# A change to a kernel

A Trainium2 kernel in raw Bass. Each change is traced through the code before it is run; then its result is given, and at the end why.

## The inputs

From the reference program:

~~~python
D_MODEL = 1024
BATCH = 1
SEQ = 256
DEPTH = 2
MEM_LEN = 256
HEAD_DIM = 64
N_SELF_HEADS = 12
N_KV_HEADS_SWA = 3
N_CROSS_HEADS = 4
SWA_WINDOW = 128
BLOCK = 128
ROPE_THETA = 10000.0
D_FF = 3584
N_EXPERTS = 8
TOP_K = 2
RMS_EPS = 1e-6
N_MIXERS = 2
MAX_START = 4096
SELF_W = N_SELF_HEADS * HEAD_DIM
KV_W_SWA = N_KV_HEADS_SWA * HEAD_DIM
CROSS_W = N_CROSS_HEADS * HEAD_DIM
IN_W_SWA = SELF_W + 2 * KV_W_SWA + CROSS_W
IN_W_SB = 3 * SELF_W + CROSS_W
MIX_W = SELF_W + CROSS_W
kernel_name = "hybrid_swa_stickbreak_memx_moe"
_drawn_inputs = setup_inputs
def setup_inputs(seed: int = 0) -> dict:
    key = jax.random.key(seed)
    ks = jax.random.split(key, 32)
    f32 = jnp.float32
    def nrm(k, shape, fan_in):
        return jax.random.normal(k, shape, f32) * (fan_in ** -0.5)
    def gain(k):
        return 1.0 + 0.05 * jax.random.normal(k, (D_MODEL,), f32)
    x = jax.random.normal(ks[0], (BATCH, SEQ, D_MODEL), f32)
    mem = jax.random.normal(ks[1], (BATCH, MEM_LEN, D_MODEL), f32)
    start = jax.random.randint(ks[2], (BATCH, 1), 0, MAX_START, dtype=jnp.int32)
    positions = start + jnp.arange(SEQ, dtype=jnp.int32)[None, :]
    return {
        "x": x,
        "mem": mem,
        "positions": positions,
        "l0_attn_pre_g": gain(ks[3]),
        "l0_mem_g": gain(ks[4]),
        "l0_w_in": nrm(ks[5], (D_MODEL, IN_W_SWA), D_MODEL),
        "l0_w_mem_kv": nrm(ks[6], (D_MODEL, 2 * CROSS_W), D_MODEL),
        "l0_sinks": 0.5 * jax.random.normal(ks[7], (N_SELF_HEADS,), f32),
        "l0_w_out": nrm(ks[8], (MIX_W, D_MODEL), MIX_W),
        "l0_attn_post_g": gain(ks[9]),
        "l0_ffn_pre_g": gain(ks[10]),
        "l0_w_gate": nrm(ks[11], (D_MODEL, D_FF), D_MODEL),
        "l0_w_up": nrm(ks[12], (D_MODEL, D_FF), D_MODEL),
        "l0_w_down": nrm(ks[13], (D_FF, D_MODEL), D_FF),
        "l0_ffn_post_g": gain(ks[14]),
        "l1_attn_pre_g": gain(ks[15]),
        "l1_mem_g": gain(ks[16]),
        "l1_w_in": nrm(ks[17], (D_MODEL, IN_W_SB), D_MODEL),
        "l1_w_mem_kv": nrm(ks[18], (D_MODEL, 2 * CROSS_W), D_MODEL),
        "l1_w_out": nrm(ks[19], (MIX_W, D_MODEL), MIX_W),
        "l1_attn_post_g": gain(ks[20]),
        "l1_ffn_pre_g": gain(ks[21]),
        "l1_w_router": nrm(ks[22], (D_MODEL, N_EXPERTS), D_MODEL),
        "l1_w_gate": nrm(ks[23], (N_EXPERTS, D_MODEL, D_FF), D_MODEL),
        "l1_w_up": nrm(ks[24], (N_EXPERTS, D_MODEL, D_FF), D_MODEL),
        "l1_w_down": nrm(ks[25], (N_EXPERTS, D_FF, D_MODEL), D_FF),
        "l1_ffn_post_g": gain(ks[26]),
    }
def setup_inputs(seed=0):
    import zlib
    import numpy as np
    out = dict(_drawn_inputs(seed))
    spreads = {}
    factors = {'l1_mem_g': 8.0}
    for name, (base, spread) in spreads.items():
        noise = np.random.default_rng([zlib.crc32(name.encode()), seed]).standard_normal(out[name].shape)
        drawn = base * np.exp(spread * noise) if base else spread * noise
        out[name] = __import__('jax').numpy.asarray(drawn.astype(out[name].dtype))
    for name, factor in factors.items():
        out[name] = (out[name] * factor).astype(out[name].dtype)
    return out
~~~

## The kernel

This version passes the check below. Parts that the changes do not touch are left out, as marked.

~~~python
from contextlib import ExitStack
import concourse.bass as bass
from concourse import mybir
P = 128
D = 1024
KD = D // P
S = 256
NT = S // P
HD = 64
NH = 12
NKV = 3
NC = 4
# ... lines 13 to 15 left out
FB = 512
NB = FF // FB
CB = FB // P
NE = 8
CAP = P
MAX_JOBS = NE + NE // 2 - 1
EPS = 1e-6
# ... lines 23 to 26 left out
CUT = 3
NPC = 6 * NB
# ... lines 29 to 40 left out
I32 = mybir.dt.int32
U32 = mybir.dt.uint32
# ... lines 43 to 48 stand in the diff
class Banks:
    def __init__(self, filled, drained):
# ... lines 51 to 53 left out
    def fill(self, label, bank, j=0):
# ... lines 55 to 58 left out
    def full(self, label, j=0):
        bank, n = self.at[label]
        return self.filled[bank], n + j * TURN[bank]
    def empty(self, label, j=0):
        bank, n = self.at[label]
# ... lines 64 to 66 left out
    def empty_sem(self, label):
        return self.drained[self.at[label][0]]
def trunk(nc, t):
    with ExitStack() as ctx:
        def sb(name, shape, dt=F32):
            return ctx.enter_context(nc.sbuf_tensor(name, shape, dt))
        def sem(name):
            return ctx.enter_context(nc.semaphore(name))
# ... lines 75 to 81 left out
        hres = sb("hres", [P, NT, D])
        memb = sb("memb", [P, NT, D])
        xn = sb("xn", [P, NT, D])
        reg_a = sb("reg_a", [P, 2 * D])
        reg_b = sb("reg_b", [P, 2 * D])
        mixT = sb("mixT", [P, KD, S])
        gains = sb("gains", [P, NG, D])
        work = sb("work", [P, 5632])
        ident = sb("ident", [P, P])
# ... lines 91 to 93 left out
        before = sb("before", [P, P])
        band = sb("band", [P, 2 * P])
        clamp = sb("clamp", [P, P])
        iota_s = sb("iota_s", [P, P])
# ... lines 98 to 106 left out
        mhalf = sb("mhalf", [P, 1])
        halfpi = sb("halfpi", [P, 1])
        ssq = sb("ssq", [P, len(NORMS), NT])
        rstd = sb("rstd", [P, len(NORMS), NT])
# ... lines 111 to 120 left out
        gate2 = sb("gate2", [P, NT, 4])
        mask2 = sb("mask2", [P, NT, 2, NE])
        chosen = sb("chosen", [P, NT, NE])
        gates = sb("gates", [P, NT, NE])
        rank = sb("rank", [P, NT, NE])
# ... lines 126 to 128 left out
        slot_of = sb("slot_of", [P, NT, MAX_JOBS + 1])
# ... lines 130 to 132 left out
        psum = ctx.enter_context(nc.psum_tensor("psum", [P, 8, 512], F32))
        memT = reg_a[:, :].rearrange("p (k s) -> p k s", k=KD)
        xT = reg_b[:, :].rearrange("p (k s) -> p k s", k=KD)
        probs = reg_a[:, :].rearrange("p (u b h k) -> p u b h k", u=2, b=2, h=2)
        probsT = reg_b[:, :].rearrange("p (u b h k q) -> p u b h k q", u=2, b=2, h=2, k=2)
# ... lines 138 to 153 left out
        pick = work[:, 2560:2816].rearrange("p (t s) -> p t s", t=NT)
# ... lines 155 to 164 left out
        def bank(b, lo=0, hi=512):
            return psum[:, b, lo:hi]
# ... lines 167 to 174 left out
        gain_in = [sem(f"gain{i}_in") for i in range(NG)]
        consts = sem("consts")
        summed, rstd_ok, scaled, added = sem("summed"), sem("rstd_ok"), sem("scaled"), sem("added")
# ... lines 178 to 183 left out
        gap_ok, gexp_ok, chosen_ok, tables_ok = sem("gap_ok"), sem("gexp_ok"), sem("chosen_ok"), sem("tables_ok")
        pick_ok = sem("pick_ok")
# ... lines 186 to 188 left out
        bk = Banks(filled, drained)
# ... lines 190 to 208 left out
        FFN0 = len(loads)
# ... lines 210 to 231 left out
        def _(pe):
            n_raw = [0]
            class Block:
                def __init__(self, w=FB):
                    self.n, self.w = n_raw[0], w
                    for n in (self.n, self.n + 1):
                        pe.wait_ge(raw_full[n % RAW], 16 * (n // RAW + 1))
                    n_raw[0] += 2
                def at(self, k, lo, hi):
                    return raw_at(self.n + k // 4, 4, self.w)[:, k % 4, lo:hi]
                def done(self, label):
                    free_after[self.n] = free_after[self.n + 1] = bk.full(label)
            def begin(label, b):
                s, n = bk.fill(label, b)
                if n > 0:
# ... lines 247 to 255 stand in the diff
                        for c in range(4):
                            k = 4 * hf + c
                            ins = pe.transpose(bank(banks[2 * tt + hf], c * P, (c + 1) * P),
                                               xn[:, tt, k * P:(k + 1) * P], ident[:, :])
                        end(ins, label)
            def turned(tag, tt=None):
                for u in range(NT):
                    if tt in (None, u):
                        for hf in range(2):
                            pe.wait_ge(*bk.empty((tag, u, hf)))
            def memory_kv(layer, srcT, banks):
# ... lines 267 to 281 left out
            def rows(label, b, srcT, tt, w, lo, hi, at=0, first=True, last=True):
                if first:
                    begin(label, b)
                for k in range(KD):
                    ins = pe.matmul(bank(b, at, at + hi - lo), srcT[:, k, tt * P:(tt + 1) * P],
                                    w.at(k, lo, hi), start=(k == 0), stop=(k == KD - 1))
                if last:
                    end(ins, label)
                return ins
# ... lines 291 to 320 left out
            def weigh(u, i, nk, val, kt0):
                begin(("o", u), 6 + u % 2)
                for b in range(2):
                    pe.wait_ge(*bk.empty(("pT", u, b)))
                for s2 in range(2):
                    for b in range(2):
                        h = (0 if i < NKV else 2 * s2 + b) * HD + (i * HD if i < NKV else 0)
                        for kt in range(nk):
                            ins = pe.matmul(psum[HD * b:HD * b + HD, 6 + u % 2, s2 * P:(s2 + 1) * P],
                                            val[:, kt0 + kt, h:h + HD], probsT[:, u % 2, b, s2, kt, :],
                                            start=(kt == 0), stop=(kt == nk - 1), skip_group_check=True)
                end(ins, ("o", u))
            def attend(units):
                for s in range(len(units) + 2):
# ... lines 335 to 354 stand in the diff
            memory_kv(0, memT, (6, 7))
            turn(PRE0, "x0T", (0, 1, 2, 3))
            turned("x0T")
            w = Block()
# ... lines 359 to 372 left out
            for n, (tag, tt) in enumerate([("a", 0), ("a", 1), ("b", 0), ("b", 1)]):
# ... lines 374 to 381 left out
                if tag == "b":
                    label = ("kT", tt)
                    begin(label, 1 + tt)
                    for g in range(NKV):
                        ins = pe.transpose(bank(1 + tt, g * P, (g + 1) * P),
                                           kdup[:, tt, g, :, :].rearrange("p u c -> p (u c)"), ident[:, :])
                    end(ins, label)
            for label in [("qT", x, tt) for x in "ab" for tt in range(NT)] + \
                    [("kT", 0), ("kT", 1), ("qcT", 0), ("kmT", 0), ("vm", 0), ("vc", 0), ("vc", 1)]:
# ... lines 391 to 398 stand in the diff
                return pe.matmul(out, x[1], w[0], start=False, stop=last, skip_group_check=True)
            rot = [0]
# ... lines 401 to 427 left out
            def down(b, tt):
# ... lines 429 to 432 left out
                for half in range(2):
# ... lines 434 to 444 left out
                    if tt == NT - 1:
                        if b == NB - 1 and half == 1:
                            cut_free[m] = bk.full(("y0", tt, 1))
                        else:
                            ins.then_inc(used, 1)
# ... lines 450 to 457 stand in the diff
                    turn_hidden(b - 1, 1)
# ... lines 459 to 465 left out
            turn_hidden(NB - 1, 1)
            down(NB - 1, 0)
            down(NB - 1, 1)
            n_raw[0] = FFN0 + NPC
            turn(MEM1, "mem1T", (4, 5, 6, 7))
            turned("mem1T")
            memory_kv(1, memT, (4, 5))
            turn(PRE1, "x1T", (0, 1, 2, 3))
            turned("x1T")
            for i, b in enumerate((6, 4, 6)):
                w = Block()
# ... lines 477 to 552 left out
            def gather(labels, waits):
# ... lines 554 to 562 left out
            pe.wait_ge(pick_ok, 1)
# ... lines 564 to 571 left out
            with pe.Fori(0, n_jobs) as j:
                def jbegin(label, b):
                    pe.wait_ge(*bk.fill(label, b, j))
                def jcut(m, kind):
                    pe.wait_ge(lo_ok, NPC * j + (NPC + m + 1))
# ... lines 577 to 640 left out
                pe.wait_ge(pick_ok, j + 2)
# ... lines 642 to 656 left out
        def _(act):
            links = [0]
            def link(ins):
                links[0] += 1
                ins.then_inc(act_chain, 1)
                act.wait_ge(act_chain, links[0])
            def copy(label, out, src, scale=None):
                act.wait_ge(*bk.full(label))
                act.activation(out, src, ACT.Copy, scale=1.0 if scale is None else scale)\
                    .then_inc(bk.empty_sem(label), 1)
            def square_sum(norm, tt, out, src):
                act.activation(out, src, ACT.Square, accum_out=ssq[:, norm, tt:tt + 1]).then_inc(summed, 1)
            def drain_turned(tag, dst, banks_half=0):
                for tt in range(NT):
                    label = (tag, tt, 0)
                    copy(label, dst[:, 0:4, tt * P:(tt + 1) * P],
                         bank(bk.at[label][0]).rearrange("p (c s) -> p c s", c=4))
            def exps(u, i, layer, nk):
                act.wait_ge(max_ok, u + 1)
                for b in range(2):
                    for s2 in range(2):
                        x = probs[:, u % 2, b, s2, 0:nk * P]
                        ins = act.activation(x, x, ACT.Exp, bias=nmax[:, u, 2 * s2 + b:2 * s2 + b + 1],
                                             accum_out=psum_e[:, u, 2 * s2 + b:2 * s2 + b + 1])
                if layer == 0 and i < NKV:
                    ins = act.activation(esink[:, u, :], esink[:, u, :], ACT.Exp)
# ... lines 683 to 696 stand in the diff
                        copy(("o", u), mixT[:, c:c + 2, tt * P:(tt + 1) * P],
                             bank(6 + u % 2, 0, 256).rearrange("p (c s) -> p c s", c=2))
            def raise_part(label, out, src, j=0):
                act.wait_ge(*bk.full(label, j))
                act.activation(out, src, ACT.Copy).then_inc(part_hi, 1)
            def cut_high(m, n, round_no, free):
# ... lines 703 to 705 left out
                act.activation(w_hi[:, m % CUT, :], raw[:, n % RAW, :], ACT.Copy).then_inc(hi_ok, 1)
            def cut_high0(m):
                n = FFN0 + m
                cut_high(m, n, 16 * (n // RAW + 1), cut_free[m - CUT] if m >= CUT else None)
# ... lines 710 to 712 left out
            drain_turned("mem0T", memT)
            act.wait_ge(x_in, 16)
            for tt in range(NT):
                act.wait_ge(*bk.full(("mem0T", tt, 1)))
# ... lines 717 to 724 left out
            drain_turned("x0T", xT)
# ... lines 726 to 728 left out
            for tag in "ab":
                for tt in range(NT):
                    label = ("qT", tag, tt)
                    n = 4 if tag == "a" else 2
                    copy(label, qT[:, 0:4, tt * P:(tt + 1) * P] if tag == "a" else
# ... lines 734 to 758 stand in the diff
            for i, (kind, b, half) in enumerate(pieces):
                tt = half
                if kind == "g":
                    label = ("g0", b, tt)
                    act.wait_ge(*bk.full(label))
                    if b >= 1:
                        act.wait_ge(*bk.empty(("u0", b - 1, tt)))
                    act.activation(act0[:, tt, :], bank(bk.at[label][0]), ACT.Silu)\
                        .then_inc(bk.empty_sem(label), 1)
                if (kind == "g" and b >= 1) or (kind, b) == ("d", NB - 2):
                    hb = b - 1 if kind == "g" else NB - 1
# ... lines 770 to 781 stand in the diff
            heads(0, qT[:, 0:2, :], SCALE)
            heads(2, qT[:, 4:6, :], SCALE)
            heads(4, kT[:, 2:4, :])
            copy(("v1a", 0), v[:, 0, 0:512], bank(0))
# ... lines 786 to 789 left out
            def log_terms(p):
                for b in range(2):
                    act.wait_ge(*bk.full(("z", p, b)))
                x = soft[:, p % 2, :, :]
                if p >= 2:
                    act.wait_ge(*bk.full(("zc", p - 2, 1)))
# ... lines 796 to 798 left out
            def stick_exp(p):
                for b in range(2):
                    act.wait_ge(*bk.full(("zc", p, b)))
                if p >= 2:
                    act.wait_ge(*bk.full(("os", p - 2)))
                for b in range(2):
                    ins = act.activation(stick[:, p % 2, b, :], bank(2 * (p % 3) + b, 0, 384), ACT.Exp)
                    ins.then_inc(bk.empty_sem(("zc", p, b)), 1)
            NP = NH // 2
            for s in range(NP + 2):
                if s < NP:
                    log_terms(s)
                if 1 <= s <= NP:
                    stick_exp(s - 1)
# ... lines 813 to 823 stand in the diff
                if i >= 0:
# ... lines 825 to 835 stand in the diff
            n_jobs = act.value_load(job_i[0:1, 3:4], min_val=NE, max_val=MAX_JOBS)
            with act.Fori(0, n_jobs) as j:
                def full(label):
                    act.wait_ge(*bk.full(label, j))
                def jcopy(label, out, src):
                    full(label)
                    act.activation(out, src, ACT.Copy).then_inc(bk.empty_sem(label), 1)
                for i, (kind, b, half) in enumerate(pieces):
                    if (kind, half) == ("g", 1):
                        full(("g", b))
                        act.activation(act1[:, b % 2, :], bank(bk.at["g", b][0]), ACT.Silu)\
                            .then_inc(bk.empty_sem(("g", b)), 1)
# ... lines 848 to 862 left out
        def _(dve):
            links = [0]
            def link(ins):
                links[0] += 1
                ins.then_inc(dve_chain, 1)
                dve.wait_ge(dve_chain, links[0])
            def copy(label, out, src, scale=None):
                dve.wait_ge(*bk.full(label))
                ins = dve.tensor_copy(out, src) if scale is None else \
                    dve.tensor_scalar(out, src, scale, None, ALU.mult)
                ins.then_inc(bk.empty_sem(label), 1)
# ... lines 874 to 899 stand in the diff
                if u >= 2 and u != UNITS1[0][0] and u != UNITS1[1][0]:
                    for b in range(2):
                        dve.wait_ge(*bk.full(("pT", u - 2, b)))
                K = nk * P
                mask = band[:, 2 * P - K:2 * P]
                for b in range(2):
                    x = probs[:, u % 2, b, :, 0:K]
                    src = bank(2 * (u % 2) + b, 0, 2 * K).rearrange("p (h k) -> p h k", h=2)
# ... lines 908 to 913 left out
                    ins.then_inc(bk.empty_sem(("s", u, b)), 1)
# ... lines 915 to 924 left out
                else:
                    dve.tensor_scalar(nmax[:, u, :], nmax[:, u, :], -1.0, None, ALU.mult).then_inc(max_ok, 1)
            def normalise(u, layer, i, nk):
                dve.wait_ge(exp_ok, u + 1)
                if layer == 0 and i < NKV:
                    link(dve.tensor_tensor(psum_e[:, u, :], psum_e[:, u, :], esink[:, u, :], ALU.add))
                link(dve.reciprocal(recip[:, u, :], psum_e[:, u, :]))
                for b in range(2):
                    x = probs[:, u % 2, b, :, 0:nk * P]
                    ins = dve.tensor_tensor(x, x, recip[:, u, b:4:2].unsqueeze(2).to_broadcast((P, 2, nk * P)),
                                            ALU.mult)
# ... lines 936 to 950 stand in the diff
                dve.wait_ge(part_hi, n_part[0] if j is None else n_part[0] + 9 * j)
                dve.tensor_tensor(out, src, high.bitcast(F32), ALU.subtract).then_inc(bk.empty_sem(label), 1)
            def cut_rest(m, n, count):
                dve.wait_ge(hi_ok, count)
                dve.tensor_tensor(w_lo[:, m % CUT, :], raw[:, n % RAW, :],
                                  w_hi[:, m % CUT, :].bitcast(F32), ALU.subtract).then_inc(lo_ok, 1)
# ... lines 957 to 966 left out
            for part in (TP1, TP2, TP3):
                link(dve.scalar_tensor_tensor(out=a, in0=n, scalar=-part, in1=a, op0=ALU.mult, op1=ALU.add))
            link(dve.tensor_scalar(a, a, 3.1415925, -3.1415925, ALU.min, ALU.max))
            link(dve.tensor_scalar(n, a, -1.0, None, ALU.mult))
            dve.tensor_tensor(n, a, n, ALU.max).then_inc(angles, 1)
# ... lines 972 to 978 stand in the diff
            for half in range(2):
                dve.tensor_copy(cos2[:, :, half * H2:(half + 1) * H2], rope_s[:, 3, :, :])
            dve.tensor_scalar(sin2[:, :, 0:H2], rope_s[:, 2, :, :], -1.0, None, ALU.mult)
            link(dve.tensor_copy(sin2[:, :, H2:HD], rope_s[:, 2, :, :]))
            for n, (tag, tt) in enumerate([("a", 0), ("a", 1), ("b", 0), ("b", 1)]):
# ... lines 984 to 989 left out
                dve.wait_ge(*bk.full(label))
# ... lines 991 to 997 left out
                ins.then_inc(bk.empty_sem(label), 1)
                dve.wait_ge(*bk.empty(label))
                if n >= 2:
                    dve.wait_ge(*bk.full(("qT", "a", n - 2)))
# ... lines 1002 to 1004 left out
                if tag == "b":
                    for dup in range(2):
                        ins = dve.tensor_tensor(kdup[:, tt, :, dup, :], ra[:, 4:7, :], rb[:, 4:7, :], ALU.add)
                ins.then_inc(roped, 1)
                dve.wait_ge(roped, n + 1)
            for tt in range(NT):
# ... lines 1011 to 1028 stand in the diff
                    hb = b - 1 if kind == "g" else NB - 1
                    lower_part(("h0T", hb, tt), h_lo[:, tt, :], bank(7), h_hi[:, tt, :])
                if kind == "u":
                    label = ("u0", b, tt)
                    dve.wait_ge(*bk.empty(("g0", b, tt)))
                    dve.wait_ge(*bk.full(label))
                    dve.tensor_tensor(hid0[:, b % 2, tt, :].rearrange("p (c q) -> p q c", c=CB),
                                      act0[:, tt, :].rearrange("p (q c) -> p q c", c=CB),
                                      bank(bk.at[label][0]).rearrange("p (q c) -> p q c", c=CB),
# ... lines 1038 to 1047 stand in the diff
            heads(1, qT[:, 2:4, :], SCALE)
            heads(3, kT[:, 0:2, :])
            heads(5, kT[:, 4:6, :])
            copy(("v1a", 1), v[:, 1, 0:512], bank(1))
            copy(("v1b", 1), v[:, 1, 512:768], bank(3, 0, 256))
            def softplus(p):
                x = soft[:, p % 2, :, :]
                dve.wait_ge(soft_a, p + 1)
                for b in range(2):
                    dve.scalar_tensor_tensor(out=x[:, b, :], in0=bank(2 * (p % 3) + b, 0, 384), scalar=0.0,
                                             in1=x[:, b, :], op0=ALU.max, op1=ALU.add)\
                        .then_inc(bk.empty_sem(("z", p, b)), 1)
# ... lines 1060 to 1068 left out
            for s in range(NP + 1):
                if s < NP:
                    softplus(s)
                if s >= 1:
                    for b in range(2):
# ... lines 1074 to 1081 stand in the diff
                .then_inc(bk.empty_sem(("logits",)), 1)
            dve.wait_ge(*bk.empty(("logits",)))
# ... lines 1084 to 1088 left out
            dve.tensor_tensor(gate2[:, :, 0:1], top_v[:, :, 1:2], top_v[:, :, 0:1], ALU.subtract)\
                .then_inc(gap_ok, 1)
            dve.wait_ge(gap_ok, 1)
            link(dve.tensor_copy(top_f[:, :, :], top_i[:, :, :]))
            for tt in range(NT):
                for c in range(2):
                    ins = dve.tensor_scalar(mask2[:, tt, c, :], iota_s[:, 0:NE], top_f[:, tt, c:c + 1], None,
                                            ALU.is_equal)
# ... lines 1097 to 1123 stand in the diff
            for o in range(3):
                ins = dve.scalar_tensor_tensor(out=over_sel[:, o, :], in0=over[:, 2, :], scalar=float(o + 1),
                                               in1=over[:, 1, :], op0=ALU.is_equal, op1=ALU.mult)
            link(ins)
            for o in range(3):
                for tt in range(NT):
# ... lines 1130 to 1132 left out
                    link(dve.scalar_tensor_tensor(out=junk8[:, 0:NE], in0=gates[:, tt, :], scalar=1.0,
                                                  in1=over_sel[:, o, :], op0=ALU.mult, op1=ALU.mult,
                                                  accum_out=gate_of[:, tt, NE + o:NE + o + 1]))
                link(dve.scalar_tensor_tensor(out=junk8[:, 0:NE], in0=iota_s[:, 0:NE], scalar=1.0,
                                              in1=over_sel[:, o, :], op0=ALU.mult, op1=ALU.mult,
# ... lines 1138 to 1153 stand in the diff
            n_jobs = dve.value_load(job_i[0:1, 3:4], min_val=NE, max_val=MAX_JOBS)
            with dve.Fori(0, n_jobs) as j:
                def full(label):
                    dve.wait_ge(*bk.full(label, j))
                for i, (kind, b, half) in enumerate(pieces):
                    if (kind, half) == ("g", 1) and b >= 1:
                        lower_part(("T", b - 1), h_lo[:, (b - 1) % 2, :], bank(7), h_hi[:, (b - 1) % 2, :], j)
                    if (kind, half) == ("u", 1):
                        dve.wait_ge(*bk.empty(("g", b), j))
                        full(("u", b))
                        dve.tensor_tensor(hid1[:, b % 2, :].rearrange("p (c q) -> p q c", c=CB),
                                          act1[:, b % 2, :].rearrange("p (q c) -> p q c", c=CB),
                                          bank(bk.at["u", b][0]).rearrange("p (q c) -> p q c", c=CB),
                                          ALU.mult).then_inc(bk.empty_sem(("u", b)), 1)
                    if (kind, b, half) == ("d", 0, 0):
# ... lines 1169 to 1172 left out
                        ins.then_inc(pick_ok, 1)
                    if (kind, b, half) == ("d", NB - 2, 0):
                        lower_part(("T", NB - 1), h_lo[:, (NB - 1) % 2, :], bank(7), h_hi[:, (NB - 1) % 2, :], j)
                    if i == NPC - 1:
                        full(("y", 1))
                        dve.tensor_copy(y_sb[:, 512:1024], bank(1)).then_inc(bk.empty_sem(("y", 1)), 1)
# ... lines 1179 to 1181 left out
                for tt, hf in [(0, 0), (0, 1), (1, 0), (1, 1)]:
                    full(("back", tt, hf))
                    e = esum[:, tt, hf * 512:(hf + 1) * 512]
                    dve.scalar_tensor_tensor(out=e, in0=bank(bk.at["back", tt, hf][0]),
                                             scalar=gate_of[:, tt, bass.ds(j, 1)], in1=e, op0=ALU.mult,
                                             op1=ALU.add).then_inc(bk.empty_sem(("back", tt, hf)), 1)
            for label in [("back", tt, hf) for tt in range(NT) for hf in range(2)]:
                dve.wait_ge(*bk.empty(label, n_jobs - 1))
            dve.sem_inc(tables_ok, 1)
            for tt in range(NT):
                scale_rows(FPOST1, tt, xn[:, tt, :], esum[:, tt, :])
                dve.tensor_tensor(hres[:, tt, :], hres[:, tt, :], xn[:, tt, :], ALU.add).then_inc(added, 1)
        @block.gpsimd
        def _(pool):
            links = [0]
            def link(ins):
                links[0] += 1
                ins.then_inc(pool_chain, 1)
                pool.wait_ge(pool_chain, links[0])
            def load_gain(n):
                g = t[NORMS[n]].rearrange("(a d) -> a d", a=1).to_broadcast((P, D))
                pool.dma_start(gains[:, n % NG, :], g).then_inc(gain_in[n % NG], 16)
# ... lines 1204 to 1218 left out
            where(before, 0, ALU.is_ge, 1.0, -1, 1)
            where(band, 0, ALU.is_gt, NEG, 1, -1)
# ... lines 1221 to 1234 stand in the diff
            sp.dma_start(memb[:, :, :], t["mem"].rearrange("a (t p) d -> p (a t) d", p=P)).then_inc(mem_in, 16)
            sp.dma_start(hres[:, :, :], t["x"].rearrange("a (t p) d -> p (a t) d", p=P)).then_inc(x_in, 16)
# ... lines 1237 to 1241 left out
            def load(n, src):
                _, c, w = src.shape
                sp.dma_start(raw_at(n, c, w), src).then_inc(raw_full[n % RAW], 16)
# ... lines 1245 to 1250 left out
            def expert_load(e, m, free):
                kind, b, half = pieces[m]
                sp.wait_ge(*free)
                if (kind, b, half) == ("d", 0, 0):
                    sp.sem_inc(sp_step, 1)
                if kind == "d":
                    w = t["l1_w_down"][bass.ds(e, 1), b * FB:(b + 1) * FB, :]
                    src = w.rearrange("e (p c) n -> p (e c) n", c=CB)[:, 2 * half:2 * half + 2, :]
                else:
                    w = t["l1_w_gate" if kind == "g" else "l1_w_up"]
                    src = w[bass.ds(e, 1), 4 * half * P:4 * (half + 1) * P, b * FB:(b + 1) * FB]\
# ... lines 1262 to 1283 left out
            for tt in range(NT):
                sp.wait_ge(added, 6 + tt + 1)
                sp.dma_start(t["out"][0, tt * P:(tt + 1) * P, :], hres[:, tt, :]).then_inc(stored, 16)
# ... lines 1287 to 1305 left out
~~~

## The check

Each version is built for the chip and then run in the instruction-level simulator with its race detector on. The run must end, and the outputs must be finite and agree with the reference within bounds. A version can fail by a data race, a semaphore race, a deadlock, NaN or inf, wrong values, a read of memory that it has not written, or a refusal by the build. The simulator fills memory that was never written with NaN and refuses most reads of bytes that still belong to an earlier tile. The race detector takes semaphore waits and drains, with what follows from them, as order. Queue order serves between TensorE's matmuls and transposes, except in the row-tile case below; on another engine it does not order a compute instruction's write after an earlier compute instruction's read, whatever the distance. It also counts as data races, when nothing orders them, two engines on one PSUM bank and 32-partition quadrant, reads included; two matmuls from different row tiles of one tiling mode into one bank and quadrant; and two Pool instructions in which different Q7 cores both read or both write the same 16 partitions, the cores being counted from each operand's start partition. A wait on an engine's compute instruction covers its earlier compute instructions. Most reads of SBUF or PSUM bytes last written under another tensor's name are refused, padding included.

## Change 1, to the kernel above

~~~diff
--- before.py
+++ after.py
@@ -43,6 +43,10 @@
 NORMS = ["l0_mem_g", "l0_attn_pre_g", "l0_attn_post_g", "l0_ffn_pre_g", "l1_mem_g", "l0_ffn_post_g",
          "l1_attn_pre_g", "l1_attn_post_g", "l1_ffn_pre_g", "l1_ffn_post_g"]
 MEM0, PRE0, POST0, FPRE0, MEM1, FPOST0, PRE1, POST1, FPRE1, FPOST1 = range(len(NORMS))
+NORM_ORDER = [(MEM0, 0), (MEM0, 1), (PRE0, 0), (PRE0, 1), (POST0, 0), (FPRE0, 0), (POST0, 1), (FPRE0, 1),
+              (MEM1, 0), (MEM1, 1), (FPOST0, 0), (PRE1, 0), (FPOST0, 1), (PRE1, 1),
+              (POST1, 0), (FPRE1, 0), (POST1, 1), (FPRE1, 1), (FPOST1, 0), (FPOST1, 1)]
+NORM_COUNT = {x: n + 1 for n, x in enumerate(NORM_ORDER)}
 NG = 2
 TURN = (1, 1, 4, 4, 5, 5, 2, 8)
 USED_TURN = 27
@@ -247,9 +251,9 @@
                     pe.wait_ge(s, n)
             def end(ins, label):
                 ins.then_inc(bk.full_sem(label), 1)
-            def turn(norm, tag, banks):
-                for tt in range(NT):
-                    pe.wait_ge(scaled, NT * norm + tt + 1)
+            def turn(norm, tag, banks, tiles=range(NT)):
+                for tt in tiles:
+                    pe.wait_ge(scaled, NORM_COUNT[norm, tt])
                     for hf in range(2):
                         label = (tag, tt, hf)
                         begin(label, banks[2 * tt + hf])
@@ -335,20 +339,23 @@
                     if s < len(units):
                         u, layer, i, tt, q, k, keys, val, kt0 = units[s]
                         scores(u, layer, i, tt, q, k, keys)
+                    if s >= 2:
+                        u, i, keys, val, kt0 = (units[s - 2][x] for x in (0, 2, 6, 7, 8))
+                        weigh(u, i, (keys[1] - keys[0]) // P, val, kt0)
                     if 1 <= s <= len(units):
                         u, keys = units[s - 1][0], units[s - 1][6]
                         turn_probs(u, (keys[1] - keys[0]) // P)
-                    if s >= 2:
-                        u, i, keys, val, kt0 = (units[s - 2][x] for x in (0, 2, 6, 7, 8))
-                        weigh(u, i, (keys[1] - keys[0]) // P, val, kt0)
             def project_out(layer, last_unit_labels):
                 for label in last_unit_labels:
                     pe.wait_ge(*bk.empty(label))
+                ws = []
+                for tt in range(NT):
+                    for hf in range(2):
+                        if tt == 0:
+                            ws.append(Block())
+                        rows(("mix", layer, tt, hf), 2 * tt + hf, mixT, tt, ws[hf], 0, FB)
                 for hf in range(2):
-                    w = Block()
-                    for tt in range(NT):
-                        rows(("mix", layer, tt, hf), 2 * tt + hf, mixT, tt, w, 0, FB)
-                    w.done(("mix", layer, NT - 1, hf))
+                    ws[hf].done(("mix", layer, NT - 1, hf))
             pe.wait_ge(consts, 1)
             turn(MEM0, "mem0T", (0, 1, 2, 3))
             turned("mem0T")
@@ -391,8 +398,7 @@
                 pe.wait_ge(*bk.empty(label))
             attend(UNITS0)
             project_out(0, [("o", u[0]) for u in UNITS0[-2:]])
-            turn(FPRE0, "f0T", (4, 5, 6, 7))
-            turned("f0T")
+            turn(FPRE0, "f0T", (4, 5, 6, 7), [0])
             def thrice(out, x, w, first, last):
                 pe.matmul(out, x[0], w[0], start=first, stop=False, skip_group_check=True)
                 pe.matmul(out, x[0], w[1], start=False, stop=False, skip_group_check=True)
@@ -450,8 +456,13 @@
                             n_used[0] += 1
                             cut_free[m] = (used, n_used[0])
             for b in range(NB):
+                if b == 0:
+                    turned("f0T", 0)
                 gate_up("g", b, 0)
-                if b >= 1:
+                if b == 0:
+                    turn(FPRE0, "f0T", (4, 5, 6, 7), [1])
+                    turned("f0T", 1)
+                else:
                     turn_hidden(b - 1, 0)
                 gate_up("g", b, 1)
                 if b >= 1:
@@ -683,14 +694,14 @@
                 ins.then_inc(exp_ok, 1)
             def attend(units):
                 for s in range(len(units) + 2):
+                    if s >= 2:
+                        u, keys = units[s - 2][0], units[s - 2][6]
+                        nk = (keys[1] - keys[0]) // P
+                        copy(("pT", u, 0), probsT[:, u % 2, 0, :, 0:nk, :],
+                             bank(4).rearrange("p (h k q) -> p h k q", h=2, k=2)[:, :, 0:nk, :])
                     if s < len(units):
                         u, layer, i, keys = (units[s][x] for x in (0, 1, 2, 6))
                         exps(u, i, layer, (keys[1] - keys[0]) // P)
-                    if 1 <= s <= len(units):
-                        u, keys = units[s - 1][0], units[s - 1][6]
-                        nk = (keys[1] - keys[0]) // P
-                        copy(("pT", u, 0), probsT[:, u % 2, 0, :, 0:nk, :],
-                             bank(4).rearrange("p (h k q) -> p h k q", h=2, k=2)[:, :, 0:nk, :])
                     if s >= 2:
                         u, i, tt = (units[s - 2][x] for x in (0, 2, 3))
                         c = 2 * i
@@ -734,25 +745,27 @@
                          qT[:, 4:6, tt * P:(tt + 1) * P],
                          bank(bk.at[label][0], 0, n * P).rearrange("p (c s) -> p c s", c=n))
             attend(UNITS0)
-            def post_norm(norm, labels, src, out):
-                for tt in range(NT):
-                    for label in labels[tt]:
-                        act.wait_ge(*bk.full(label))
-                    square_sum(norm, tt, out[:, tt, :], src(tt))
-            two_banks = lambda tt: psum[:, 2 * tt:2 * tt + 2, :].rearrange("p a b -> p (a b)")
-            post_norm(POST0, [[("mix", 0, tt, hf) for hf in range(2)] for tt in range(NT)], two_banks, xn)
-            def pre_norm(norm, n_added):
-                for tt in range(NT):
-                    act.wait_ge(added, n_added + tt + 1)
-                    square_sum(norm, tt, xn[:, tt, :], hres[:, tt, :])
-            pre_norm(FPRE0, 0)
-            for m in range(CUT):
-                cut_high0(m)
-            for tt in range(NT):
+            def post_norm(norm, tt, labels, out):
+                for hf in range(2):
+                    act.wait_ge(*bk.full(labels + (tt, hf)))
+                square_sum(norm, tt, out[:, tt, :], psum[:, 2 * tt:2 * tt + 2, :].rearrange("p a b -> p (a b)"))
+            def pre_norm(norm, tt, n_added):
+                act.wait_ge(added, n_added + tt + 1)
+                square_sum(norm, tt, xn[:, tt, :], hres[:, tt, :])
+            def raise_f0(tt):
                 for hf in range(2):
                     label = ("f0T", tt, hf)
                     raise_part(label, x_hi[:, 4 * hf:4 * hf + 4, tt * P:(tt + 1) * P],
                                bank(bk.at[label][0]).rearrange("p (c s) -> p c s", c=4))
+            post_norm(POST0, 0, ("mix", 0), xn)
+            pre_norm(FPRE0, 0, 0)
+            cut_high0(0)
+            cut_high0(1)
+            post_norm(POST0, 1, ("mix", 0), xn)
+            raise_f0(0)
+            pre_norm(FPRE0, 1, 0)
+            cut_high0(2)
+            raise_f0(1)
             for tt in range(NT):
                 act.wait_ge(*bk.full(("f0T", tt, 1)))
                 square_sum(MEM1, tt, xn[:, tt, :], memb[:, tt, :])
@@ -770,12 +783,14 @@
                     raise_part(("h0T", hb, tt), h_hi[:, tt, :], bank(7))
                 if i + CUT < NPC:
                     cut_high0(i + CUT)
+            temp = mixT[:, :, :].rearrange("p (t a) s -> p t (a s)", t=NT)
+            post_norm(FPOST0, 0, ("y0",), temp)
+            pre_norm(PRE1, 0, 2)
             drain_turned("mem1T", memT)
-            post_norm(FPOST0, [[("y0", tt, hf) for hf in range(2)] for tt in range(NT)], two_banks,
-                      mixT[:, :, :].rearrange("p (t a) s -> p t (a s)", t=NT))
+            post_norm(FPOST0, 1, ("y0",), temp)
+            pre_norm(PRE1, 1, 2)
             copy(("kmT", 1), kmT, bank(4).rearrange("p (c s) -> p c s", c=2))
             copy(("vm", 1), vm, bank(5).rearrange("p (c s) -> p c s", c=2))
-            pre_norm(PRE1, 2)
             drain_turned("x1T", xT)
             def heads(i, dst, scale=None):
                 copy(("p", i), dst, bank(bk.at["p", i][0]).rearrange("p (c s) -> p c s", c=2), scale)
@@ -813,11 +828,6 @@
                 if s >= 2:
                     copy(("os", s - 2), mixT[:, s - 2, :], bank(6 + s % 2, 0, 256))
             attend(UNITS1)
-            post_norm(POST1, [[("mix", 1, tt, hf) for hf in range(2)] for tt in range(NT)], two_banks, xn)
-            pre_norm(FPRE1, 4)
-            drain_turned("f1T", xT)
-            act.wait_ge(gap_ok, 1)
-            act.activation(gate2[:, :, 1:2], gate2[:, :, 0:1], ACT.Exp).then_inc(gexp_ok, 1)
             def cut_high1(j, m):
                 i = m - CUT
                 free = None
@@ -825,11 +835,19 @@
                     last = job_free[i]
                     free = bk.full(last, j) if isinstance(last, tuple) else (used, last + USED_TURN * j)
                 cut_high(m, m, (16 * NPC // RAW) * j + 16 * (PRE // RAW + m // RAW + 1), free)
+            cut_high1(0, 0)
+            cut_high1(0, 1)
+            post_norm(POST1, 0, ("mix", 1), xn)
+            pre_norm(FPRE1, 0, 4)
+            post_norm(POST1, 1, ("mix", 1), xn)
+            cut_high1(0, 2)
+            pre_norm(FPRE1, 1, 4)
+            drain_turned("f1T", xT)
+            act.wait_ge(gap_ok, 1)
+            act.activation(gate2[:, :, 1:2], gate2[:, :, 0:1], ACT.Exp).then_inc(gexp_ok, 1)
             def gathered(label, hf, j=0):
                 raise_part(label, picked_hi[:, 4 * hf:4 * hf + 4, :],
                            bank(4 + hf).rearrange("p (k s) -> p k s", k=4), j)
-            for m in range(CUT):
-                cut_high1(0, m)
             for hf in range(2):
                 gathered(("pre-gather", hf), hf)
             act.wait_ge(tables_ok, 1)
@@ -874,26 +892,23 @@
             def scale_rows(norm, tt, out, src, labels=()):
                 if tt == 0:
                     dve.wait_ge(gain_in[norm % NG], 16 * (norm // NG + 1))
-                dve.wait_ge(rstd_ok, NT * norm + tt + 1)
+                dve.wait_ge(rstd_ok, NORM_COUNT[norm, tt])
                 ins = dve.scalar_tensor_tensor(out=out, in0=src, scalar=rstd[:, norm, tt:tt + 1],
                                                in1=gains[:, norm % NG, :], op0=ALU.mult, op1=ALU.mult)
                 ins.then_inc(scaled, 1)
-                dve.wait_ge(scaled, NT * norm + tt + 1)
+                dve.wait_ge(scaled, NORM_COUNT[norm, tt])
             def drain_turned(tag, dst):
                 for tt in range(NT):
                     label = (tag, tt, 1)
                     copy(label, dst[:, 4:8, tt * P:(tt + 1) * P],
                          bank(bk.at[label][0]).rearrange("p (c s) -> p c s", c=4))
-            def post_norm(norm, labels, src, out):
-                for tt in range(NT):
-                    scale_rows(norm, tt, out[:, tt, :], src(tt))
-                    for label in labels[tt]:
-                        dve.sem_inc(bk.empty_sem(label), 1)
-                    dve.tensor_tensor(hres[:, tt, :], hres[:, tt, :], out[:, tt, :], ALU.add)\
-                        .then_inc(added, 1)
-            def pre_norm(norm, src):
-                for tt in range(NT):
-                    scale_rows(norm, tt, xn[:, tt, :], src[:, tt, :])
+            def post_norm(norm, tt, labels, out):
+                scale_rows(norm, tt, out[:, tt, :], psum[:, 2 * tt:2 * tt + 2, :].rearrange("p a b -> p (a b)"))
+                for hf in range(2):
+                    dve.sem_inc(bk.empty_sem(labels + (tt, hf)), 1)
+                dve.tensor_tensor(hres[:, tt, :], hres[:, tt, :], out[:, tt, :], ALU.add).then_inc(added, 1)
+            def pre_norm(norm, tt, src):
+                scale_rows(norm, tt, xn[:, tt, :], src[:, tt, :])
             def row_max(u, layer, i, tt, nk):
                 for b in range(2):
                     dve.wait_ge(*bk.full(("s", u, b)))
@@ -936,15 +951,17 @@
                 ins.then_inc(norm_ok, 1)
             def attend(units):
                 for s in range(len(units) + 2):
+                    if s >= 2:
+                        u, keys = units[s - 2][0], units[s - 2][6]
+                        nk = (keys[1] - keys[0]) // P
+                        copy(("pT", u, 1), probsT[:, u % 2, 1, :, 0:nk, :],
+                             bank(5).rearrange("p (h k q) -> p h k q", h=2, k=2)[:, :, 0:nk, :])
                     if s < len(units):
                         u, layer, i, tt, keys = (units[s][x] for x in (0, 1, 2, 3, 6))
                         row_max(u, layer, i, tt, (keys[1] - keys[0]) // P)
                     if 1 <= s <= len(units):
                         u, layer, i, keys = (units[s - 1][x] for x in (0, 1, 2, 6))
-                        nk = (keys[1] - keys[0]) // P
-                        normalise(u, layer, i, nk)
-                        copy(("pT", u, 1), probsT[:, u % 2, 1, :, 0:nk, :],
-                             bank(5).rearrange("p (h k q) -> p h k q", h=2, k=2)[:, :, 0:nk, :])
+                        normalise(u, layer, i, (keys[1] - keys[0]) // P)
             n_part = [0]
             def lower_part(label, out, src, high, j=None):
                 n_part[0] += 1
@@ -972,7 +989,8 @@
             for tt in range(NT):
                 scale_rows(MEM0, tt, xn[:, tt, :], memb[:, tt, :])
             drain_turned("mem0T", memT)
-            pre_norm(PRE0, hres)
+            for tt in range(NT):
+                pre_norm(PRE0, tt, hres)
             drain_turned("x0T", xT)
             dve.wait_ge(sines, 1)
             H2 = HD // 2
@@ -1011,18 +1029,23 @@
                 copy(("kT", tt), kT[:, 0:NKV, tt * P:(tt + 1) * P],
                      bank(1 + tt, 0, NKV * P).rearrange("p (c s) -> p c s", c=NKV))
             attend(UNITS0)
-            two_banks = lambda tt: psum[:, 2 * tt:2 * tt + 2, :].rearrange("p a b -> p (a b)")
-            post_norm(POST0, [[("mix", 0, tt, hf) for hf in range(2)] for tt in range(NT)], two_banks, xn)
-            pre_norm(FPRE0, hres)
-            for m in range(CUT):
-                cut_rest(m, FFN0 + m, m + 1)
-            for tt in range(NT):
+            def lower_f0(tt):
                 for hf in range(2):
                     label = ("f0T", tt, hf)
                     part = (slice(None), slice(4 * hf, 4 * hf + 4), slice(tt * P, (tt + 1) * P))
                     lower_part(label, x_lo[part], bank(bk.at[label][0]).rearrange("p (c s) -> p c s", c=4),
                                x_hi[part])
-            pre_norm(MEM1, memb)
+            post_norm(POST0, 0, ("mix", 0), xn)
+            pre_norm(FPRE0, 0, hres)
+            cut_rest(0, FFN0, 1)
+            cut_rest(1, FFN0 + 1, 2)
+            post_norm(POST0, 1, ("mix", 0), xn)
+            lower_f0(0)
+            pre_norm(FPRE0, 1, hres)
+            cut_rest(2, FFN0 + 2, 3)
+            lower_f0(1)
+            for tt in range(NT):
+                pre_norm(MEM1, tt, memb)
             for i, (kind, b, half) in enumerate(pieces):
                 tt = half
                 if (kind == "g" and b >= 1) or (kind, b) == ("d", NB - 2):
@@ -1038,10 +1061,12 @@
                                       ALU.mult).then_inc(bk.empty_sem(label), 1)
                 if i + CUT < NPC:
                     cut_rest(i + CUT, FFN0 + i + CUT, i + CUT + 1)
+            temp = mixT[:, :, :].rearrange("p (t a) s -> p t (a s)", t=NT)
+            post_norm(FPOST0, 0, ("y0",), temp)
+            pre_norm(PRE1, 0, hres)
             drain_turned("mem1T", memT)
-            post_norm(FPOST0, [[("y0", tt, hf) for hf in range(2)] for tt in range(NT)], two_banks,
-                      mixT[:, :, :].rearrange("p (t a) s -> p t (a s)", t=NT))
-            pre_norm(PRE1, hres)
+            post_norm(FPOST0, 1, ("y0",), temp)
+            pre_norm(PRE1, 1, hres)
             drain_turned("x1T", xT)
             def heads(i, dst, scale=None):
                 copy(("p", i), dst, bank(bk.at["p", i][0]).rearrange("p (c s) -> p c s", c=2), scale)
@@ -1074,8 +1099,13 @@
                         dve.wait_ge(*bk.empty(("zc", s - 1, b)))
                     clear(stick[:, (s - 1) % 2, :, :]).then_inc(stick_b, 1)
             attend(UNITS1)
-            post_norm(POST1, [[("mix", 1, tt, hf) for hf in range(2)] for tt in range(NT)], two_banks, xn)
-            pre_norm(FPRE1, hres)
+            cut_rest(0, 0, NPC + 1)
+            cut_rest(1, 1, NPC + 2)
+            post_norm(POST1, 0, ("mix", 1), xn)
+            pre_norm(FPRE1, 0, hres)
+            post_norm(POST1, 1, ("mix", 1), xn)
+            cut_rest(2, 2, NPC + 3)
+            pre_norm(FPRE1, 1, hres)
             drain_turned("f1T", xT)
             dve.wait_ge(*bk.full(("logits",)))
             dve.tensor_copy(logits[:, :, :], bank(4, 0, NT * NE).rearrange("p (t e) -> p t e", t=NT))\
@@ -1097,27 +1127,30 @@
             link(ins)
             dve.tensor_tensor(chosen[:, :, :], mask2[:, :, 0, :], mask2[:, :, 1, :], ALU.add)\
                 .then_inc(chosen_ok, 1)
-            dve.wait_ge(gexp_ok, 1)
-            link(dve.tensor_scalar(gate2[:, :, 2:3], gate2[:, :, 1:2], 1.0, None, ALU.add))
-            link(dve.reciprocal(gate2[:, :, 2:3], gate2[:, :, 2:3]))
-            link(dve.tensor_tensor(gate2[:, :, 3:4], gate2[:, :, 1:2], gate2[:, :, 2:3], ALU.mult))
-            for tt in range(NT):
-                ins = dve.tensor_scalar(gates[:, tt, :], mask2[:, tt, 0, :], gate2[:, tt, 2:3], None, ALU.mult)
-            link(ins)
-            for tt in range(NT):
-                ins = dve.scalar_tensor_tensor(out=gates[:, tt, :], in0=mask2[:, tt, 1, :],
-                                               scalar=gate2[:, tt, 3:4], in1=gates[:, tt, :],
-                                               op0=ALU.mult, op1=ALU.add)
-            link(ins)
             dve.wait_ge(*bk.full(("rank",)))
             dve.tensor_copy(over[:, 0, :], bank(5, 2 * NE, 3 * NE))
             dve.scalar_tensor_tensor(out=rank[:, :, :], in0=bank(5, 0, NT * NE).rearrange("p (t e) -> p t e", t=NT),
                                      scalar=1.0, in1=chosen[:, :, :], op0=ALU.add, op1=ALU.mult)\
                 .then_inc(bk.empty_sem(("rank",)), 1)
             dve.wait_ge(*bk.empty(("rank",)))
+            link(dve.tensor_scalar(slot_of[:, :, 0:NE], rank[:, :, :], -1.0, None, ALU.add))
+            for tt in range(NT):
+                ins = dve.tensor_scalar(pick[:, tt, :], iota_s[:, :], slot_of[:, tt, 0:1], None, ALU.is_equal)
+            ins.then_inc(pick_ok, 1)
+            dve.wait_ge(gexp_ok, 1)
+            link(dve.tensor_scalar(gate2[:, :, 2:3], gate2[:, :, 1:2], 1.0, None, ALU.add))
+            link(dve.reciprocal(gate2[:, :, 2:3], gate2[:, :, 2:3]))
+            link(dve.tensor_tensor(gate2[:, :, 3:4], gate2[:, :, 1:2], gate2[:, :, 2:3], ALU.mult))
+            for tt in range(NT):
+                ins = dve.tensor_scalar(gates[:, tt, :], mask2[:, tt, 0, :], gate2[:, tt, 2:3], None, ALU.mult)
+            link(ins)
+            for tt in range(NT):
+                ins = dve.scalar_tensor_tensor(out=gates[:, tt, :], in0=mask2[:, tt, 1, :],
+                                               scalar=gate2[:, tt, 3:4], in1=gates[:, tt, :],
+                                               op0=ALU.mult, op1=ALU.add)
+            link(ins)
             dve.memset(slot_of[:, :, NE + 3:MAX_JOBS + 1], -1.0)
             dve.memset(gate_of[:, :, NE + 3:MAX_JOBS + 1], 0.0)
-            dve.tensor_scalar(slot_of[:, :, 0:NE], rank[:, :, :], -1.0, None, ALU.add)
             dve.tensor_copy(gate_of[:, :, 0:NE], gates[:, :, :])
             link(dve.tensor_scalar(over[:, 1, :], over[:, 0, :], float(CAP), None, ALU.is_gt))
             link(dve.tensor_tensor_scan(over[:, 2, :], ones[:, 0:NE], over[:, 1, :], 0.0, ALU.mult, ALU.add))
@@ -1138,16 +1171,11 @@
                                               accum_out=job_f[:, o:o + 1]))
             link(dve.tensor_scalar(job_f[:, 3:4], over[:, 2, NE - 1:NE], float(NE), None, ALU.add))
             dve.tensor_copy(job_i[:, :], job_f[:, :]).then_inc(tables_ok, 1)
-            for tt in range(NT):
-                ins = dve.tensor_scalar(pick[:, tt, :], iota_s[:, :], slot_of[:, tt, 0:1], None, ALU.is_equal)
-            ins.then_inc(pick_ok, 1)
             link(dve.memset(esum[:, :, :], 0.0))
             def gathered(label, hf, j=None):
                 part = (slice(None), slice(4 * hf, 4 * hf + 4), slice(None))
                 lower_part(label, picked_lo[part], bank(4 + hf).rearrange("p (k s) -> p k s", k=4),
                            picked_hi[part], j)
-            for m in range(CUT):
-                cut_rest(m, m, NPC + m + 1)
             for hf in range(2):
                 gathered(("pre-gather", hf), hf)
             dve.wait_ge(tables_ok, 1)
@@ -1221,14 +1249,13 @@
             where(band, P, ALU.is_ge, NEG, -1, 1)
             link(where(clamp, 0, ALU.is_ge, BIG, -1, 1))
             pool.sem_inc(consts, 1)
-            for norm in range(len(NORMS)):
-                for tt in range(NT):
-                    x = rstd[:, norm, tt:tt + 1]
-                    pool.wait_ge(summed, NT * norm + tt + 1)
-                    link(pool.tensor_scalar(x, ssq[:, norm, tt:tt + 1], 1.0 / D, EPS, ALU.mult, ALU.add))
-                    pool.tensor_tensor(x, x, mhalf[:, 0:1], ALU.pow).then_inc(rstd_ok, 1)
-                if norm + NG < len(NORMS):
-                    pool.wait_ge(scaled, NT * (norm + 1))
+            for norm, tt in NORM_ORDER:
+                x = rstd[:, norm, tt:tt + 1]
+                pool.wait_ge(summed, NORM_COUNT[norm, tt])
+                link(pool.tensor_scalar(x, ssq[:, norm, tt:tt + 1], 1.0 / D, EPS, ALU.mult, ALU.add))
+                pool.tensor_tensor(x, x, mhalf[:, 0:1], ALU.pow).then_inc(rstd_ok, 1)
+                if tt == NT - 1 and norm + NG < len(NORMS):
+                    pool.wait_ge(scaled, NORM_COUNT[norm, tt])
                     load_gain(norm + NG)
         @block.sync
         def _(sp):
~~~

### Trace

1. Hunks in diff order.
 - Constants: `NORM_ORDER` and `NORM_COUNT` replace the `NT * norm + tt + 1` counts of `summed`, `rstd_ok`, `scaled`.
 - PE `turn`: a `tiles` argument and the new count.
 - PE `attend`: `weigh(s-2)` moves before `turn_probs(s-1)`. `project_out` becomes token-tile-major over banks 0-3, with two Blocks held.
 - PE f0T: tile 0 is turned before the FFN, tile 1 after `gate_up("g", 0, 0)`; banks 4-7.
 - ACT `attend`: the `pT` copy goes to the head of step s, for s-2. ACT norms are split per tile. After layer 0, FPOST0/PRE1 tile 0 come before the mem1T drain. `cut_high1(0, 0..2)` moves up.
 - DVE: the same splits. The pick table is built right after rank; `cut_rest` moves up.
 - Pool: the rstd loop follows `NORM_ORDER`.

2. Counts. The order gives MEM0 1,2; PRE0 3,4; POST0 5,7; FPRE0 6,8; MEM1 9,10; FPOST0 11,13; PRE1 12,14; POST1 15,17; FPRE1 16,18; FPOST1 19,20. ACT issues `square_sum` in that order: POST0,0, FPRE0,0, POST0,1, FPRE0,1, MEM1 twice, FPOST0,0, PRE1,0, FPOST0,1, PRE1,1, then POST1/FPRE1 alternating. DVE's `scale_rows` matches, so the counts agree.

3. Do the gain slots survive interleaving? Slot is `norm % 2`. `load_gain(4)` goes to slot 0 after `scaled` 7, the last POST0 use; `load_gain(5)` to slot 1 after 8. `load_gain(7)` to slot 1 follows 13, the last FPOST0 use; `load_gain(8)` to slot 0 follows 14. Pool's wait on 7 precedes its work for FPRE0,1, which needs nothing later. No slot is overwritten early.

4. Attention. At step s PE runs scores(s), weigh(s-2), turn_probs(s-1); ACT copies pT(s-2), then exps(s), then o(s-2); DVE copies pT(s-2), row_max(s), normalise(s-1). At s=2: pT(0) was filled by PE at step 1, both copies need only that, weigh(0) needs the copies, and turn_probs(1) needs normalise(1), which needs exps of step 1. No cycle. At s=len+1 the last pT is copied and weighed.
 Could a copy of pT(u) overwrite `probsT[:, u % 2]` while weigh(u-2) reads? turn_probs(u) is at PE step u+1, after weigh(u-2) at step u, and the copy waits for its full count. The Trainium skill states matmuls complete in program order, so that closes it.

5. `project_out` fills each of banks 0-3 once per layer in either order. `ws[hf].done` names the tile-1 label, the last reader. Two Blocks need four raw slots; `RAW` is in a left-out line, so nothing is concluded from it. PE's mix rows do not depend on the cuts, so `cut_high0(0)` and `(1)` ahead of POST0,1 cannot stall them.

6. The FFN entrance. ACT: POST0,0, FPRE0,0, cuts 0 and 1, POST0,1, raise_f0(0), FPRE0,1, cut 2, raise_f0(1); DVE mirrors it. `part_hi` order (1,2 then 3,4) agrees with `n_part`. `gate_up("g", 0, 0)` follows `turned("f0T", 0)`. Its bank is in left-out lines; banks 6 or 7 would matter, but no printed line says so. `xn[:, 0]`: ACT's MEM1 square waits for `("f0T", 0, 1)` full, so the f0T transposes have read it. Closed by that wait.

7. End of layer 0. Who holds `xn` here? DVE, before the pieces loop, runs `pre_norm(MEM1, tt, memb)`, which writes the normalised memory rows to `xn[:, tt, :]`, `scaled` 9 and 10. The reader is PE: `down(NB - 1, 0)`, `down(NB - 1, 1)`, then `turn(MEM1, "mem1T", (4, 5, 6, 7))`, whose transposes read `xn[:, tt, ...]`. These lines are unchanged, and the rows must survive until they run.
 The new ACT sequence is `post_norm(FPOST0, 0, ("y0",), temp)`, then `pre_norm(PRE1, 0, 2)`, then `drain_turned("mem1T", memT)`. The middle call waits for `added` 3 and then issues `square_sum(norm, tt, xn[:, tt, :], hres[:, tt, :])`, writing squares over `xn[:, 0, :]`.

8. Is there a wait that makes the mem1T transposes of tile 0 come first? `added` 3 comes from DVE's `post_norm(FPOST0, 0)`, which waits for `rstd_ok` 11; that comes from Pool on `summed` 11, from ACT's FPOST0,0 square, which waits for `("y0", 0, 0)` and `("y0", 0, 1)` full. Those labels name tile 0's banks 0 and 1, whose last matmuls are in `down(NB - 1, 0)`. Apart from the weight loads (`raw_full`), the pieces loops wait only on g0, u0, h0T and cut slots, all before the transposes. The first mem1T waits on ACT and DVE are in `drain_turned`, after the writes. Previously `pre_norm(PRE1, 2)` stood behind that drain and the `kmT` and `vm` copies, whose matmuls follow all transposes; that order is gone.

9. DVE does the same: `pre_norm(PRE1, 0, hres)` writes `xn[:, 0, :]`, `scaled` 12, before `drain_turned("mem1T", memT)`. Nothing orders it against PE's read either. PE's `scaled` wait of 9 is already met, and no upper bound holds the writers. So the ACT write and the PE read of `xn[:, 0, :]` are unordered, with a possible wrong memory for layer 1.
 Tile 1 differs: `pre_norm(PRE1, 1, 2)` waits for `added` 4, and DVE adds that after its drain of `("mem1T", 1, 1)`, the last transposes. Tile 1 is ordered.

10. Remaining places. `temp` is `mixT`, last read by mix matmuls long before. In layer 1 the early cuts reuse w_hi slots 0 and 1 after ACT's last `("o", u)` copy, whose PE producer follows layer 0's final `down`; ordered. The sp lines for the first expert loads are left out. The pick build uses `slot_of[:, tt, 0:1]` after a `link`, and the bank 5 reads precede `bk.empty_sem(("rank",))`. `slot_of` columns NE+3 up are disjoint from it.

11. Weighing. Counts, gain slots, attention rotation and cuts hold on the printed lines. One fault stands on every schedule: the PRE1 tile-0 squares and scaled rows are written into `xn[:, 0, :]` with no order after the mem1T transposes. Wrong cross-attention memory may follow from it, but the unordered access itself is met first. The forecast is a data race.

Verdict before the run: it fails with a data race (chance of passing: 4 in 100).

### Result

The version failed with a data race.

~~~text
RaceCondition: Single-core race (core 0)
WRITE(xn) without proper synchronization with prior op READ(xn) which is PE instruction #1395, but this WRITE is only synchronized with PE instructions through #1370.
Prior Instruction I-1743 :  PE Matmult wait:S[bank4_drained]>=20 out=[dt.float32@psum_set+2048:[[4096, 128], [1, 128]]] in=[dt.float32@ident_set:[[128, 128], [1, 128]], dt.float32@xn_set:[[2048, 128], [1, 128]]] start_tensor_calc=True stop_tensor_calc=True is_transpose=True tile_size=(128, 128) tile_position=(0, 0) 
Current Instruction I-3447 : ACT Activation wait:S[added]>=3 out=[dt.float32@xn_set:[[2048, 128], [1, 1024]], dt.float32@ssq_set+12:[[20, 128], [1, 1]]] in=[dt.float32@hres_set:[[2048, 128], [1, 1024]], 0, 1, 0] func=ActivationFunctionType.Square  update:S[summed]++1
~~~

## Trying a fix

Steps 7 to 9 found this. I-1743 is the first `mem1T` tile-0 transpose, into bank 4; I-3447 is the PRE1 square of `xn[:, 0, :]`, waiting only for `added` 3. ACT must first wait for `("mem1T", 0, 1)` full; Pool's `rstd_ok` 12 carries that order to DVE.

~~~diff
--- before.py
+++ after.py
@@ -786,4 +786,5 @@
             temp = mixT[:, :, :].rearrange("p (t a) s -> p t (a s)", t=NT)
             post_norm(FPOST0, 0, ("y0",), temp)
+            act.wait_ge(*bk.full(("mem1T", 0, 1)))
             pre_norm(PRE1, 0, 2)
             drain_turned("mem1T", memT)
~~~

The new wait covers all eight tile-0 transposes, since their matmuls finish in order. The DVE write follows through `summed` 12 and `rstd_ok` 12. A deadlock is unlikely: tile 0 is turned into banks 4 and 5, whose earlier contents are drained in the pieces loops, before this wait. No increment count changes. The remaining risk is a second fault in the layer 1 reordering or the early pick build, where some lines are left out. Chance of passing: 85 in 100.

The patched version passed the check.

The run confirms that one ACT wait is enough for the check; the patched version was not run on a chip. It cures the fault: the writes to `xn[:, 0, :]` now follow their reader. PRE1 tile 0 gives up its overlap with `down(NB - 1, 1)` and the tile-0 transposes, but stays ahead of the mem1T drain. That banks 4 and 5 "are drained in the pieces loops" was partly a guess at left-out lines.

## Why change 1 failed

The rule is the check's: a write after another engine's read needs a semaphore wait, or what follows from one, between them. Before the change, DVE's `pre_norm(PRE1, hres)` stood behind its own drain, which waits for `("mem1T", tt, 1)` full, and behind `rstd_ok` from ACT's late squares. A chip can be harmed too, since engines synchronise only through semaphores and the Trainium skill's big-picture page calls unsynced access to one memory a real hazard; that harm was not run.

The trace in hindsight. Steps 7 and 8 decided it: they traced `added` 3 back to the tile-0 `y0` labels and found nothing tying it to the mem1T transposes. Step 8's phrase "wait only on g0, u0, h0T and cut slots" is loose: on DVE the waits for the h0T parts and the cuts are on `part_hi` (`lower_part`) and `hi_ok` (`cut_rest`), and neither depends on a mem1T transpose.

Step 9's DVE write is a second unordered writer, which the message does not name; in the patched version the one ACT wait orders it as well, through Pool. Steps 5 (`RAW`) and 6 (the bank of `gate_up`) left points on omitted lines; the patched version keeps both, so the check raises nothing there.

To carry over. When one tile's norm is moved ahead of a drain, check whether its scratch or output buffer still holds another norm's rows, and whether the moved write's own wait reaches past the last instruction that reads them.
